# A change to a kernel

A Trainium2 kernel in Tile. Each change is traced through the code before it is run; then its result is given, and at the end why.

## The inputs

From the reference program:

~~~python
D_MODEL = 1024
BATCH = 1
SEQ = 1024
DEPTH = 1
N_MIXERS = 2
N_HYENA_LAYERS = (DEPTH + N_MIXERS - 1) // N_MIXERS
N_NA_LAYERS = DEPTH // N_MIXERS
GRID_W = 64
RMS_EPS = 1e-6
HY_SHORT_CONV = 3
HY_EMB_DIM = 33
HY_N_BANDS = (HY_EMB_DIM - 1) // 2
HY_FILTER_WIDTH = 64
HY_FAST_DECAY_PCT = 0.3
HY_SLOW_DECAY_PCT = 1.5
HY_DECAY_TARGET = 1e-2
NA_HEADS = 16
NA_HEAD_DIM = D_MODEL // NA_HEADS
NA_KH = 8
NA_KW = 16
FFN_HIDDEN = -(-8 * D_MODEL // (3 * 256)) * 256
kernel_name = "hybrid_hyena_natten_encoder"
_drawn_inputs = setup_inputs
def setup_inputs(seed: int = 0) -> dict:
    key = jax.random.key(seed)
    ks = iter(jax.random.split(key, 40))
    nrm = lambda shape, scale: scale * jax.random.normal(next(ks), shape, jnp.float32)
    D, F, NH, NN = D_MODEL, FFN_HIDDEN, N_HYENA_LAYERS, N_NA_LAYERS
    base_decay = jnp.abs(jnp.linspace(math.log(HY_DECAY_TARGET) / HY_SLOW_DECAY_PCT,
                                      math.log(HY_DECAY_TARGET) / HY_FAST_DECAY_PCT, D, dtype=jnp.float32))
    return {
        "x": nrm((BATCH, SEQ, D), 1.0),
        "norm_mix": 1.0 + nrm((DEPTH, D), 0.02),
        "norm_ffn": 1.0 + nrm((DEPTH, D), 0.02),
        "norm_final": 1.0 + nrm((D,), 0.02),
        "hy_w_in": nrm((NH, D, 3 * D), D ** -0.5),
        "hy_b_in": nrm((NH, 3 * D), 0.02),
        "hy_conv_w": nrm((NH, HY_SHORT_CONV, 3 * D), HY_SHORT_CONV ** -0.5),
        "hy_conv_b": nrm((NH, 3 * D), 0.02),
        "hy_f_w1": nrm((NH, HY_EMB_DIM, HY_FILTER_WIDTH), HY_EMB_DIM ** -0.5),
        "hy_f_b1": nrm((NH, HY_FILTER_WIDTH), 0.02),
        "hy_f_w2": nrm((NH, HY_FILTER_WIDTH, HY_FILTER_WIDTH), HY_FILTER_WIDTH ** -0.5),
        "hy_f_b2": nrm((NH, HY_FILTER_WIDTH), 0.02),
        "hy_f_w3": nrm((NH, HY_FILTER_WIDTH, HY_FILTER_WIDTH), HY_FILTER_WIDTH ** -0.5),
        "hy_f_b3": nrm((NH, HY_FILTER_WIDTH), 0.02),
        "hy_f_freq": 1.0 + nrm((NH, HY_FILTER_WIDTH), 0.02),
        "hy_f_wout": nrm((NH, HY_FILTER_WIDTH, 2 * D), HY_FILTER_WIDTH ** -0.5),
        "hy_decay": base_decay * (1.0 + nrm((NH, 2, D), 0.05)),
        "hy_skip": nrm((NH, D), 0.5),
        "hy_w_out": nrm((NH, D, D), D ** -0.5),
        "hy_b_out": nrm((NH, D), 0.02),
        "na_w_qkv": nrm((NN, D, 3 * D), D ** -0.5),
        "na_b_qkv": nrm((NN, 3 * D), 0.02),
        "na_rpb": nrm((NN, NA_HEADS, 2 * NA_KH - 1, 2 * NA_KW - 1), 0.02),
        "na_w_o": nrm((NN, D, D), D ** -0.5),
        "na_b_o": nrm((NN, D), 0.02),
        "ffn_w_gate": nrm((DEPTH, D, F), D ** -0.5),
        "ffn_w_up": nrm((DEPTH, D, F), D ** -0.5),
        "ffn_w_down": nrm((DEPTH, F, D), F ** -0.5),
    }
def setup_inputs(seed=0):
    import zlib
    import numpy as np
    out = dict(_drawn_inputs(seed))
    spreads = {}
    factors = {'norm_mix': 3.148,
     'norm_ffn': 12.898,
     'norm_final': 8.961,
     'hy_b_in': 3.52,
     'hy_conv_b': 3.364,
     'hy_f_b1': 8.0,
     'hy_f_b2': 8.0,
     'hy_f_b3': 8.0,
     'hy_f_freq': 8.0,
     'hy_decay': 3.354,
     'hy_b_out': 22.552}
    for name, (base, spread) in spreads.items():
        noise = np.random.default_rng([zlib.crc32(name.encode()), seed]).standard_normal(out[name].shape)
        drawn = base * np.exp(spread * noise) if base else spread * noise
        out[name] = __import__('jax').numpy.asarray(drawn.astype(out[name].dtype))
    for name, factor in factors.items():
        out[name] = (out[name] * factor).astype(out[name].dtype)
    return out
~~~

## The kernel

This version passes the check below. Parts that the changes do not touch are left out, as marked.

~~~python
from contextlib import ExitStack
import numpy as np
import concourse.bass as bass
import concourse.tile as tile
from concourse import mybir
from concourse.masks import make_identity
from concourse._compat import with_exitstack
F32 = mybir.dt.float32
F32R = mybir.dt.float32r
AF = mybir.ActivationFunctionType
ALU = mybir.AluOpType
AX = mybir.AxisListType
D = 1024
L = 1024
F = 2816
P = 128
NB = 8
TCKW = dict(schedule_with_timeline_sim=True)
POS = (0, 1, 3, 6, 4, 5, 7, 2)
KAPPA = float(np.sqrt(0.5))
EPS = 1e-6
MAGIC = 12582912.0
INV2PI = float(np.float32(1.0 / (2.0 * np.pi)))
PI_IN = float(np.nextafter(np.float32(np.pi), np.float32(0)))
# ... lines 25 to 55 left out
def packed(inputs, const):
    def diag2(w):
        n, c = w.shape
        o = np.zeros((2 * n, 2 * c), np.float32)
        o[:n, :c] = w
        o[n:, c:] = w
        return o
    def columns(v, n):
        return np.asarray(v).reshape(n, P).T
# ... lines 65 to 70 left out
    vec = [np.tile(np.asarray(inputs[k]).reshape(64), 2)[:, None] for k in
# ... lines 72 to 89 left out
def hyena_ffn_kernel(ctx: ExitStack, tc: tile.TileContext, a: dict, out: bass.AP):
    nc = tc.nc
    V, S, G, T = nc.vector, nc.scalar, nc.gpsimd, nc.tensor
    xv = a["x"][0].rearrange("(m j) d -> m j d", j=NB)
    ov = out[0].rearrange("(m j) d -> m j d", j=NB)
    TERMS = ((0, 0), (0, 1), (1, 0))
    sb = ctx.enter_context(tc.tile_pool(name="sb", bufs=1))
    ps = ctx.enter_context(tc.tile_pool(name="ps", bufs=2, space=bass.MemoryType.PSUM))
    def mm_psum(name):
        return ps.tile([P, 1024], F32, tag="mm", name=name)
    def cv_psum(name):
        return ps.tile([P, 1024], F32, tag="cv", name=name)
    def slot(tag, name, shape=(1024,), dt=F32):
        return sb.tile([P, *shape], dt, tag=tag, name=name)
    def small(name, *shape, tag=None, bufs=1, dt=F32):
        return sb.tile([P, *shape], dt, tag=tag or name, name=name, bufs=bufs)
    def load(dst, src):
        return nc.sync.dma_start(dst, src).ins
    def split(hi, lo, src, eng=None):
        S.copy(hi, src)
        (eng or V).tensor_tensor(lo, src, hi.bitcast(F32), ALU.subtract)
    u2 = [
        [slot(f"u{part}{th}", f"u{part}{th}", (NB, 512), F32R) for th in range(2)]
        for part in "hl"
    ]
    def gemm(pt, w, k, first, last, halves=(0, 1)):
        for ti, (wi, ui) in enumerate(TERMS):
            for h in halves:
                T.matmul(
                    pt[:, h * 512 : (h + 1) * 512],
                    w[wi],
                    u2[ui][h][:, k, :],
                    start=first and ti == 0,
                    stop=last and ti == len(TERMS) - 1,
                )
    def low_dma(hi, lo, src):
        S.activation(lo, hi.bitcast(F32), AF.Copy, scale=-1.0)
        G.dma_start(lo.bitcast(F32), src, accum_op=ALU.add)
    def split_dma(hi, lo, src):
        S.copy(hi, src)
        low_dma(hi, lo, src)
    def split_y(i, src, eng=None):
        for th in range(2):
            split(u2[0][th][:, i, :], u2[1][th][:, i, :], src[:, th * 512 : (th + 1) * 512], eng)
# ... lines 134 to 142 left out
    def rstd_of(ss, n, nm):
        w = small(nm, 32, tag=f"rs{n}", bufs=2)
        rt, r0, q = (w[:, i * n : (i + 1) * n] for i in range(3))
        S.activation(rt, ss, AF.Sqrt, bias=epst)
        return ss, rt, r0, q
    def rstd_rest(ss, rt, r0, q):
        V.reciprocal(r0, rt)
        V.scalar_tensor_tensor(q, ss, EPS, r0, ALU.add, ALU.mult)
        V.scalar_tensor_tensor(q, q, -0.5, r0, ALU.mult, ALU.mult)
        V.scalar_tensor_tensor(r0, q, 1.5, r0, ALU.add, ALU.mult)
        return r0
    w_raw, w_hl = {}, {}
    w_count = [0]
    def w_load(n, tag="wt"):
        wt = slot(tag, f"wt{n}", (NB, P))
        load(wt, a["hy_w_in"][0][:, n * P : (n + 1) * P].rearrange("(k p) c -> p k c", p=P))
        w_raw[n] = wt
    def w_high(n, tag=None):
        whl = slot(tag or f"whl{w_count[0] % 2}", f"whl{n}", (2, NB, P), F32R)
        w_count[0] += 1
        S.copy(whl[:, 0], w_raw[n])
        w_hl[n] = whl[:, 0], whl[:, 1]
    def w_low(n):
        low_dma(*w_hl[n], w_raw.pop(n))
    def w_split(n):
        w_high(n)
        w_low(n)
    z_psum = {}
    def project(n, ks, halves=(0, 1)):
        if n not in z_psum:
            z_psum[n] = mm_psum(f"z{n}")
        for k in ks:
            gemm(z_psum[n], [x[:, k, :] for x in w_hl[n]], k, k == 0, k == NB - 1, halves)
# ... lines 176 to 220 left out
    def idle_products(n):
        for _ in range(n):
            T.transpose(idle[:, 0:P], ident, ident)
    def spread_weight():
        for h in range(2):
            c = slice(h * 512, (h + 1) * 512)
            pt = cv_psum(f"gain{h}")
            T.matmul(pt[:, 0:512], rows[0:1, 1, 0:P], rows[0:1, 0, c], start=True, stop=True)
            V.tensor_scalar(gmix[:, c], pt[:, 0:512], 1.0, None, ALU.mult)
    xns, tps = {}, {}
    def square(j):
        S.activation(
            slot("sT", f"jk{j}"), xs[j], AF.Square, scale=1.0 / 32.0, accum_out=sums[:, j : j + 1]
        )
    rs = {}
    roots = {}
    def root(j, n=1):
        roots[j] = rstd_of(sums[:, j : j + n], n, f"ra{j}")
    def rstd(j, n=1):
        r = rstd_rest(*roots.pop(j))
        for q in range(n):
            rs[j + q] = r[:, q : q + 1]
    def scaled(j):
        xn = xns[j] = slot(("s0", "s1", "xz", "vz")[j % 4], f"xn{j}")
        V.scalar_tensor_tensor(xn, xs[j], rs[j], gmix, ALU.mult, ALU.mult)
    def turn_in(j):
        pt = (mm_psum if j in (0, 2) else cv_psum)(f"tp{j}")
        for k in range(NB):
            T.transpose(pt[:, k * P : (k + 1) * P], xns[j][:, k * P : (k + 1) * P], ident)
        tps[j] = pt.rearrange("p (k m) -> p k m", k=NB)
    def u_of(part, j):
        return u2[part][j // 4][:, :, j % 4 * P : (j % 4 + 1) * P]
    def u_high(j):
        S.copy(u_of(0, j), tps[j])
    def u_low(j):
        V.tensor_tensor(u_of(1, j), tps[j], u_of(0, j).bitcast(F32), ALU.subtract)
    def conv_params():
        bi, cw = cols[:, 0:24], [cols[:, 24 + 24 * i : 48 + 24 * i] for i in range(3)]
        V.tensor_tensor(beta, cw[0], cw[1], ALU.add)
        V.tensor_tensor(beta, beta, cw[2], ALU.add)
        V.tensor_tensor(beta, beta, bi, ALU.mult)
        V.tensor_tensor(beta, beta, cols[:, 96:120], ALU.add)
        V.scalar_tensor_tensor(edge[:, :, 0], cw[0], -1.0, bi, ALU.mult, ALU.mult)
        V.scalar_tensor_tensor(edge[:, :, 1], cw[2], -1.0, bi, ALU.mult, ALU.mult)
    mlp_psum = {}
    def half(t, li):
        return t[:, li // 2, li % 2 * 512 : (li % 2 + 1) * 512]
    def mlp_mm(li):
        pm = mlp_psum[li] = cv_psum(f"pmlp{li}")
        T.matmul(
            pm[:, 0:512],
            (w1, w2, w3)[li],
            feat if li == 0 else half(hnn, li - 1),
            start=True,
            stop=True,
        )
    def mlp_turns(li):
        ar = half(ark, li)
        V.tensor_scalar(ar, mlp_psum[li][:, 0:512], cols2[:, li + 1 : li + 2], turn, ALU.add, ALU.mult)
    def mlp_wrap(li):
        ar, kq = half(ark, li), half(ark, 3)
        V.tensor_scalar(kq, ar, MAGIC, None, ALU.add)
        V.scalar_tensor_tensor(ar, kq, MAGIC, ar, ALU.subtract, ALU.subtract)
    def mlp_sin(li):
        S.activation(half(hnn, li), half(ark, li), AF.Sin, scale=-2.0 * PI_IN)
    def both_mm():
        pm = mlp_psum[3] = cv_psum("pboth")
        for h in range(2):
            T.matmul(pm[:, h * 512 : (h + 1) * 512], both[:, h], half(hnn, 2), start=True, stop=True)
    def hs_parts():
        for h in range(2):
            c = slice(h * 512, (h + 1) * 512)
            pm = mlp_psum[3][:, c]
            S.copy(hs[:, c], pm)
            V.tensor_tensor(hs[64:128, c], pm[64:128], hs[64:128, c].bitcast(F32), ALU.subtract)
# ... lines 296 to 308 left out
    yd = ctx.enter_context(tc.tile_pool(name="yd", bufs=1, space=bass.MemoryType.DRAM))
    xb = yd.tile([P, NB, 1024], F32, tag="xb", name="xb")
    ydram = [yd.tile([P, 1024], F32, tag=f"yd{i}", name=f"yd{i}") for i in range(NB - 2)]
    def weights_of(n):
        return (cols[:, 24 + 24 * i + n : 25 + 24 * i + n] for i in range(3))
    def conv_base(z, n):
        _, w1_, _ = weights_of(n)
        S.activation(z, z_psum[n], AF.Identity, bias=beta[:, n : n + 1], scale=w1_)
    def conv_rest(z, n):
        w0, _, w2_ = weights_of(n)
# ... lines 319 to 329 left out
    def tap_buf():
        if not tap_bufs:
            two = slot("gg0", "taps", (2, 1024))
            tap_bufs.extend([two[:, 0], two[:, 1], slot("ct_g", "tap2")])
        n_tap[0] += 1
        return tap_bufs[(n_tap[0] - 1) % 3]
    second = {}
    def conv_dma(z, n, between=None):
        w0, _, w2_ = weights_of(n)
        pt = z_psum.pop(n)
        ta, tb = tap_buf(), tap_buf()
        S.activation(ta[:, 128:1024], pt[:, 0:896], AF.Copy, scale=w0)
        S.activation(ta[:, 1:128], pt[:, 896:1023], AF.Copy, scale=w0)
        S.copy(ta[:, 0:1], edge[:, n, 0:1])
        G.dma_start(z, ta, accum_op=ALU.add)
        if between:
            between()
        S.activation(tb[:, 0:896], pt[:, 128:1024], AF.Copy, scale=w2_)
        S.activation(tb[:, 896:1023], pt[:, 1:128], AF.Copy, scale=w2_)
        S.copy(tb[:, 1023:1024], edge[:, n, 1:2])
        second[n] = z, tb
    def second_tap(n):
        z, tb = second.pop(n)
        G.dma_start(z, tb, accum_op=ALU.add)
    def ab_tiles(tag, nm):
        ab = slot(tag, nm + "ab", (2, 2, 4, P))
        return ab[:, 0], ab[:, 1]
    def butterfly(av, bv, o, nm, packed=False):
# ... lines 358 to 361 left out
        of = o.rearrange("p r q c -> p (r q) c")
# ... lines 363 to 365 left out
        cc = ct[:, 0:4].rearrange("p (r q) c -> p r q c", r=2)
        uu, vv = ct[:, 4:6], ct[:, 6:8]
        d0, d1 = (3, 2) if packed else (2, 3)
        d1s = av[:, ::-1, d1]
        b2s = bv[:, ::-1, b2]
        steps = [
            (cc, av[:, :, 0:2], a23, ALU.add),
            (a23, av[:, :, 0:2], a23, ALU.subtract),
            (uu, bv[:, :, 1], bv[:, :, b3], om),
            (vv, bv[:, :, 1], bv[:, :, b3], op_),
            (o[:, :, 0], cc[:, :, 0], cc[:, :, 1], ALU.add),
# ... lines 377 to 380 left out
            (af[:, 1:5:3], bv[:, :, 0], b2s, ALU.subtract),
            (bf[:, 0:6:5], uu, vv[:, ::-1], ALU.add),
            (bf[:, 1:5:3], uu, vv[:, ::-1], ALU.subtract),
        ]
        for n, (dst, x, y, op) in enumerate(steps):
# ... lines 386 to 391 left out
    def run(steps, n=None):
        for x in steps:
            if x == n:
                return
    def first_level(pt, av, bv, r):
        ar, br = (t[:, r].rearrange("p j c -> p (j c)") for t in (av, bv))
        S.copy(br, pt[:, 512:1024])
        V.tensor_tensor(ar, pt[:, 0:512], br, ALU.add)
        V.tensor_tensor(br, pt[:, 0:512], br, ALU.subtract)
    F_ = {}
    fwq = slot("fwq", "fwq", (2, 2, 2, P), F32R)
    class Filter:
        def __init__(f, i):
            f.i = i
            c = slice(i * P, (i + 1) * P)
            f.fw = small(f"fw{i}", 2, P, tag="fw")
            f.dc = small(f"dc{i}", 2, P, tag="dc", bufs=2)
            src = a["hy_f_wout"][0].rearrange("k (h d) -> k h d", h=2)[:, :, c]
            load(f.fw[0:64], src)
            load(f.fw[64:128], src)
            load(f.dc, a["hy_decay"][0][:, c].partition_broadcast(P))
            F_[i] = f
        def ready(f):
            i = f.i
            f.fwh, f.fwl = fwq[:, i % 2, 0], fwq[:, i % 2, 1]
            S.copy(f.fwh, f.fw)
            S.activation(f.dc, f.dc, AF.Abs)
            f.hw = slot("hw", f"hw{i}", (NB, 2, P))
        def window(f, j):
            S.activation(f.hw[:, j], f.dc, AF.Exp, scale=negt[:, j : j + 1])
        def low(f):
            V.tensor_tensor(f.fwl, f.fw, f.fwh.bitcast(F32), ALU.subtract)
        def windows(f):
            f.ready()
            f.low()
            for j in range(NB):
                f.window(j)
# ... lines 429 to 439 left out
        def taps(f):
            for hf in range(2):
                hv = f.hw[:, 4 * hf : 4 * hf + 4].rearrange("p j h c -> p (j h c)")
                V.tensor_tensor(hv, f.ph[hf], hv, ALU.mult)
            V.memset(f.hw[0:1, 0, 1, :], 0.0)
# ... lines 445 to 454 left out
        def first(f, r):
            if r == 0:
                f.av, f.bv = ab_tiles("ab_g", f"g{f.i}")
            first_level(f.pg[r], f.av, f.bv, r)
        def butterfly(f):
            f.gg = slot("gg1", f"gg{f.i}", (2, NB, P))
            return butterfly(f.av, f.bv, f.gg, f"g{f.i}")
        def absolute(f):
            f.hv = f.hw.rearrange("p j h c -> p (j h c)")
            S.activation(f.hv, f.hv, AF.Abs)
        def norm(f):
            f.l1 = l1s[:, f.i % 2]
            for n in (1024, 512, 256):
                V.tensor_tensor(f.hv[:, 0:n], f.hv[:, 0:n], f.hv[:, n : 2 * n], ALU.add)
            V.tensor_tensor(f.l1, f.hv[:, 0:128], f.hv[:, 128:256], ALU.add)
# ... lines 470 to 473 left out
    def x1_base(b):
        z = blocks[b]
        z.xz = slot("xz", f"xz{b}")
        conv_base(z.xz, 8 + b)
    def x1_rest(b):
        conv_rest(blocks[b].xz, 8 + b)
    def v_conv(b, between=None):
        z = blocks[b]
        z.vz = slot("vz", f"vz{b}")
        conv_base(z.vz, 16 + b)
        conv_dma(z.vz, 16 + b, between)
    def x0_conv(b, last=False):
        z = blocks[b]
        z.x0 = slot("vz" if last else "x0", f"x0{b}")
        conv_base(z.x0, b)
        if last:
            conv_rest(z.x0, b)
        else:
            conv_dma(z.x0, b)
    def signal(b):
        z = blocks[b]
        z.s = slot(f"s{b % 2}", f"sig{b}")
        V.tensor_tensor(z.s, z.vz, z.xz, ALU.mult)
    def turn_signal(b):
        z = blocks[b]
        z.pst = cv_psum(f"pst{b}")
        for j in range(NB):
            T.transpose(z.pst[:, j * P : (j + 1) * P], z.s[:, j * P : (j + 1) * P], ident)
    def turned_signal(b):
        z = blocks[b]
        z.sT = slot("sT", f"sT{b}", (NB, P))
        S.copy(z.sT.rearrange("p j c -> p (j c)"), z.pst)
    def forward_mm(b):
        z = blocks[b]
        z.pp = []
        for r in range(2):
            pt = cv_psum(f"pp{b}_{r}")
            for j in range(NB):
                T.matmul(
                    pt[:, j * P : (j + 1) * P], fwd[r][:, j, :], z.sT[:, j, :], start=True, stop=True
                )
            z.pp.append(pt)
    def forward_first(b, r):
        z = blocks[b]
        if r == 0:
            z.av, z.bv = ab_tiles("ab_d", f"s{b}")
        first_level(z.pp[r], z.av, z.bv, r)
    def forward_rest(b):
        z = blocks[b]
        z.ss = slot("ss", f"ss{b}", (2, NB, P))
        return butterfly(z.av, z.bv, z.ss, f"s{b}")
    def pointwise(b):
        z, gg = blocks[b], F_[b].gg
        z.cr = slot("cr", f"cr{b}", (2, NB, P))
        V.tensor_tensor(z.cr, z.ss[:, 0:1].broadcast_to([P, 2, NB, P]), gg[:, ::-1], ALU.mult)
        V.tensor_tensor(z.ss[:, 0], z.ss[:, 1], gg[:, 0], ALU.mult)
        V.scalar_tensor_tensor(z.ss[:, 1], z.ss[:, 1], -1.0, gg[:, 1], ALU.mult, ALU.mult)
        V.tensor_tensor(z.cr, z.cr, z.ss, ALU.add)
    def inverse(b):
        z = blocks[b]
        av, bv = ab_tiles("ab_d", f"y{b}")
        V.tensor_tensor(av, z.cr[:, :, 0:4], z.cr[:, :, 4:8], ALU.add)
        V.tensor_tensor(bv, z.cr[:, :, 0:4], z.cr[:, :, 4:8], ALU.subtract)
        z.vv = slot("cr", f"vv{b}", (2, NB, P))
        run(butterfly(av, bv, z.vv, f"y{b}", packed=True))
    def inverse_mm(b):
        z = blocks[b]
        z.pn = cv_psum(f"pn{b}")
        T.matmul(z.pn[:, 0:1], F_[b].l1, ones, start=True, stop=True)
        z.py = cv_psum(f"py{b}")
        for j in range(NB):
            o = z.py[:, j * P : (j + 1) * P]
            T.matmul(o, z.vv[:, 1, POS[j], :], inv[:, 0, j, :], start=True, stop=False)
            T.matmul(o, z.vv[:, 0, POS[j], :], inv[:, 1, j, :], start=False, stop=True)
    def skip_scale(b):
        s = blocks[b].s
        S.activation(s, s, AF.Copy, scale=cols2[:, 4 + b : 5 + b])
    def scale_of(b):
        z = blocks[b]
        z.rn = small(f"rn{b}", 1, tag="rn", bufs=2)
        V.reciprocal(z.rn, z.pn[:, 0:1])
    def finish(b):
        z = blocks[b]
        if not hasattr(z, "rn"):
            scale_of(b)
        V.scalar_tensor_tensor(z.s, z.py, z.rn, z.s, ALU.mult, ALU.add)
    def gate(b):
        z = blocks[b]
        V.tensor_tensor(z.s, z.s, z.x0, ALU.mult)
        if b < NB - 2:
            load(ydram[b], z.s)
        else:
            split_y(b, z.s)
    def x_plus_bias(j):
        load(xb[:, j], xv[:, j, :])
    def add_bias(j):
        G.dma_start(xb[:, j], a["hy_b_out"].partition_broadcast(P)[:, 0, :], accum_op=ALU.add)
    def first_half(n, ti):
        piece(n, 0, 512, ti)
# ... lines 573 to 681 left out
    conv_params()
    F_[0].low()
    hs_parts()
    z0 = blocks[0]
# ... lines 686 to 691 left out
    F_[0].window(4)
    F_[0].window(5)
    F_[0].window(6)
    F_[0].window(7)
    conv_rest(z0.vz, 16)
    second_half(8, 1)
    second_half(8, 2)
    first_half(8, 2)
    def period(b):
        nxt = b + 1 < NB
        f = F_[b]
        f.taps_mm()
        x1_base(b)
        f.taps()
        early, late = (17 + b, b) if nxt else (b, None)
        project(early, (0, 1))
        if b > 0:
            second_tap(b - 1)
        x1_rest(b)
        signal(b)
        f.spectrum_mm()
        f.first(0)
        if nxt:
            w_split(b)
            w_load(9 + b)
        turn_signal(b)
        f.first(1)
        turned_signal(b)
        project(early, (2,))
        f.absolute()
        steps = f.butterfly()
        run(steps, 4)
        forward_mm(b)
        forward_first(b, 0)
        forward_first(b, 1)
        project(early, range(3, NB))
        run(steps)
        f.norm()
        if b > 0:
            skip_scale(b - 1)
            inverse_mm(b - 1)
        if nxt:
            w_split(9 + b)
            if 1 <= b <= 4:
                x_plus_bias(2 * b - 2)
                x_plus_bias(2 * b - 1)
            Filter(b + 1)
            v_conv(b + 1)
            project(b, range(NB))
        run(forward_rest(b))
        if b > 0:
            finish(b - 1)
        if nxt:
            n2 = 18 + b if b + 2 < NB else b + 1
            w_load(n2)
            F_[b + 1].windows()
            second_tap(17 + b)
        pointwise(b)
        if b > 0:
            gate(b - 1)
        inverse(b)
        if nxt:
            w_split(n2)
            if 1 <= b <= 4:
                add_bias(2 * b - 2)
                add_bias(2 * b - 1)
            if b + 2 < NB:
                w_load(b + 1)
            x0_conv(b)
            project(9 + b, range(NB))
    for b in range(NB - 1):
        period(b)
    wo = a["hy_w_out"][0].rearrange("(k p) d -> p k d", p=P)
    wo_slots = (("whl0", "gg0", "fwd01", "ab_g"), ("hw", "gg1", "ss", "ab_d"))
    wos = [[None] * 4, [None] * 4]
    wo_raw = {}
    def wo_load(h, q, tag):
        raw = wo_raw[h, q] = slot(tag, f"wo{h}{q}", (2, 512))
        load(raw, wo[:, 2 * q : 2 * q + 2, h * 512 : (h + 1) * 512])
    def wo_split(h, q):
        hl = slot(wo_slots[h][q], f"wohl{h}{q}", (2, 2, 512), F32R)
        split_dma(hl[:, 0], hl[:, 1], wo_raw.pop((h, q)))
        wos[h][q] = hl[:, 0], hl[:, 1]
    yrs = {}
    def y_load(k, t):
        yrs[k] = t
        load(t, ydram[k])
    def y_high(k):
        for th in range(2):
            S.copy(u2[0][th][:, k, :], yrs[k][:, th * 512 : (th + 1) * 512])
    def y_low(k):
        for th in range(2):
            low_dma(u2[0][th][:, k, :], u2[1][th][:, k, :], yrs[k][:, th * 512 : (th + 1) * 512])
    def out_mm(o, h, j, k, terms=range(len(TERMS))):
        th, m = divmod(j, 4)
        for ti in terms:
            yi, wi = TERMS[ti]
            T.matmul(
                o,
                u2[yi][th][:, k, m * P : (m + 1) * P],
                wos[h][k // 2][wi][:, k % 2, :],
                start=(k == 0 and ti == 0),
                stop=(k == NB - 1 and ti == len(TERMS) - 1),
            )
    PAIRS = [(j, j + 4) for j in range(4)]
    po = []
    def out_part(m, ks, terms=range(len(TERMS))):
        for k in ks:
            for q, j in enumerate(PAIRS[m]):
                out_mm(po[m][:, q * 512 : (q + 1) * 512], 0, j, k, terms)
    x1_tags = ("x0", "s0", "xz", "sT", "ct_g", "ct_d", "s1", "vz")
    x1 = {}
    def x1_load(j):
        x1[j] = slot(x1_tags[j], f"x1{j}")
        load(x1[j], xb[:, j])
    b, f = NB - 1, F_[NB - 1]
    f.taps_mm()
    x1_base(b)
    f.taps()
    project(b, (0, 1))
    second_tap(b - 1)
    wo_load(0, 0, "wt")
    wo_split(0, 0)
    y_load(0, slot("hs", "yr0"))
    x1_rest(b)
    signal(b)
    wo_load(0, 1, "xz")
    wo_load(0, 2, "wt")
    y_load(1, slot("ct_g", "yr1"))
    f.spectrum_mm()
    f.first(0)
    turn_signal(b)
    f.first(1)
    turned_signal(b)
    project(b, (2,))
    steps = f.butterfly()
    run(steps, 4)
    wo_split(0, 1)
    forward_mm(b)
    forward_first(b, 0)
    forward_first(b, 1)
    project(b, range(3, NB))
    run(steps)
    y_load(2, slot("fwd2", "yr2"))
    y_load(3, slot("sT", "yr3"))
    wo_split(0, 2)
    f.absolute()
    skip_scale(b - 1)
    f.norm()
    inverse_mm(b - 1)
    scale_of(b - 1)
    x0_conv(b, True)
    wo_load(0, 3, "xz")
    yr45 = slot("whl1", "yr45", (2, 1024))
    y_load(4, yr45[:, 0])
    y_load(5, yr45[:, 1])
    wo_load(1, 0, "wt")
    po += [mm_psum("po00"), mm_psum("po01"), cv_psum("po02")]
    for k in range(6):
        y_high(k)
        y_low(k)
        for m in range(3):
            out_part(m, (k,), (0, 1))
    wo_split(0, 3)
    run(forward_rest(b))
    pointwise(b)
    for k in range(6):
        for m in range(3):
            out_part(m, (k,), (2,))
    finish(b - 1)
    gate(b - 1)
    wo_split(1, 0)
    x1_load(4)
    gffn = slot("fwd2", "gffn")
    load(gffn, a["norm_ffn"].partition_broadcast(P)[:, 0, :])
    x1_load(2)
    x1_load(3)
    wo_load(1, 1, "whl1")
    x1_load(0)
    x1_load(1)
    inverse(b)
    skip_scale(b)
    wo_load(1, 2, "wt")
    wo_load(1, 3, "hs")
    wo_split(1, 1)
    x1_load(5)
    out_part(0, (6,), (0, 2))
    out_part(1, (6,), (0, 2))
    out_part(0, (6,), (1,))
    inverse_mm(b)
    out_part(1, (6,), (1,))
    out_part(2, (6,))
    finish(b)
    gate(b)
    wo_split(1, 2)
    x1_load(7)
    x1_load(6)
    po.append(cv_psum("po03"))
    out_part(3, range(7))
    wo_split(1, 3)
    S.sqrt(warm, ones)
    NF = F // P
    NP = NF // 2
    HD = [yd.tile([P, NP, 512], F32, tag=f"hd{i}", name=f"hd{i}") for i in range(7)]
    X1D = [yd.tile([P, 1024], F32, tag=f"xd{j}", name=f"xd{j}") for j in range(NB)]
    wg, wu, wd = a["ffn_w_gate"][0], a["ffn_w_up"][0], a["ffn_w_down"][0]
    def store(dst, src):
        G.dma_start(dst, src)
    sq2a = small("sq2", NB, 2)
    sq2 = [sq2a[:, j] for j in range(NB)]
    def x1_half(j, h, o):
        c = slice(h * 512, (h + 1) * 512)
        V.tensor_tensor(x1[j][:, c], x1[j][:, c], o, ALU.add)
        S.activation(
            slot("junk", f"jq{j}{h}", (512,)),
            x1[j][:, c],
            AF.Square,
            scale=1.0 / 32.0,
            accum_out=sq2[j][:, h : h + 1],
        )
        load(X1D[j][:, c], x1[j][:, c])
    for m in range(4):
        out_part(m, (NB - 1,))
        for q, j in enumerate(PAIRS[m]):
            x1_half(j, 0, po[m][:, q * 512 : (q + 1) * 512])
    hyena.close()
    tops, rqs = {}, {}
    def t_op(nm, hi_tag, lo_tags):
        hi = slot(hi_tag, f"{nm}h", (4, 512), F32R)
        if len(lo_tags) == 1:
            lo = [slot(lo_tags[0], f"{nm}l", (4, 512), F32R)]
        else:
            lo = [slot(t, f"{nm}l{i}", (2, 512), F32R) for i, t in enumerate(lo_tags)]
        tops[nm] = (hi, lo)
    def norm_begin(j):
        w = rqs[j] = small(f"rq{j}", 32, tag="rs1", bufs=2)
        V.scalar_tensor_tensor(w[:, 0:1], sq2[j][:, 1:2], EPS, sq2[j][:, 0:1], ALU.add, ALU.add)
        S.sqrt(w[:, 1:2], w[:, 0:1])
    def norm_end(j):
        sc, rt, r0, q = (rqs[j][:, i : i + 1] for i in range(4))
        V.reciprocal(r0, rt)
        V.scalar_tensor_tensor(q, sc, -0.5, r0, ALU.mult, ALU.mult)
        V.tensor_tensor(q, q, r0, ALU.mult)
        V.scalar_tensor_tensor(r0, q, 1.5, r0, ALU.add, ALU.mult)
        for h in range(2):
            d = x1[j][:, h * 512 : (h + 1) * 512]
            V.scalar_tensor_tensor(d, d, r0, gffn[:, h * 512 : (h + 1) * 512], ALU.mult, ALU.mult)
    def normed(j):
        norm_begin(j)
        norm_end(j)
    def turned(j):
        pt = cv_psum(f"tp{j}")
        for k in range(NB):
            T.transpose(pt[:, k * P : (k + 1) * P], x1[j][:, k * P : (k + 1) * P], ident)
        return pt.rearrange("p (k m) -> p k m", k=NB)
    def cols_of(m):
        return slice(m * P, (m + 1) * P)
    def top_left(m, pt):
        ms = cols_of(m)
        S.copy(u2[0][0][:, :, ms], pt)
        S.copy(x1[m].rearrange("p (k m) -> p k m", k=NB), pt)
        return lambda: V.tensor_tensor(
            u2[1][0][:, :, ms], pt, u2[0][0][:, :, ms].bitcast(F32), ALU.subtract
        )
    class Right:
        def __init__(t, m, pt):
            t.m, t.ms, t.pt = m, cols_of(m), pt
            if m < 3:
                tt = slot("inv", f"tt{m}", (4, 4, P))
                t.t3, t.t2, t.t1, t.t4 = (tt[:, i] for i in range(4))
            else:
                ta, tb = slot("s1", "tta", (2, 4, P)), slot("xz", "ttb", (2, 4, P))
                t.t3, t.t2, t.t1, t.t4 = ta[:, 0], ta[:, 1], tb[:, 0], tb[:, 1]
            t.left = x1[m].rearrange("p (i k m) -> p i k m", i=2, k=4)
            t.b12, t.b22 = pt[:, 0:4], pt[:, 4:8]
        def sums12(t):
            S.copy(t.t3, t.b12)
            V.tensor_tensor(t.t1, t.b12, t.left[:, 0], ALU.subtract)
            V.tensor_tensor(t.t2, t.b22, t.t1, ALU.subtract)
        def sum3(t):
            V.tensor_tensor(t.t3, t.b22, t.t3, ALU.subtract)
        def sum4(t):
            V.tensor_tensor(t.t4, t.left[:, 1], t.t2, ALU.subtract)
        def high(t, nm):
            S.copy(tops[nm][0][:, :, t.ms], t.src(nm))
        def src(t, nm):
            return {"T1": t.t1, "T2": t.t2, "T3": t.t3}[nm]
        def low(t, nm, eng):
            hi, lo = tops[nm]
            n = 4 // len(lo)
            for x, l in enumerate(lo):
                ks = slice(x * n, (x + 1) * n)
                if eng is None:
                    low_dma(hi[:, ks, t.ms], l[:, :, t.ms], t.src(nm)[:, ks])
                else:
                    eng.tensor_tensor(
                        l[:, :, t.ms], t.src(nm)[:, ks], hi[:, ks, t.ms].bitcast(F32), ALU.subtract
                    )
        def part(t, nm, eng):
            t.high(nm)
            t.low(nm, eng)
        def t4_high(t):
            S.copy(u2[0][1][:, 0:4, t.ms], t.t4)
        def t4_low(t, eng):
            hi, lo = (u2[x][1][:, 0:4, t.ms] for x in range(2))
            if eng is None:
                low_dma(hi, lo, t.t4)
            else:
                eng.tensor_tensor(lo, t.t4, hi.bitcast(F32), ALU.subtract)
        def b22_high(t):
            S.copy(u2[0][1][:, 4:8, t.ms], t.b22)
        def b22_low(t):
            V.tensor_tensor(
                u2[1][1][:, 4:8, t.ms], t.b22, u2[0][1][:, 4:8, t.ms].bitcast(F32), ALU.subtract
            )
    def top_sums(m, pt):
        t = Right(m, pt)
        t.sums12()
        t.sum3()
        t.part("T2", V)
        t.sum4()
        t.part("T3", G)
        t.part("T1", G)
        t.t4_high()
        t.t4_low(G)
        t.b22_high()
        return t.b22_low
    def b_op(nm):
        if nm in tops:
            hi, lo = tops[nm]
            n = 4 // len(lo)
            return lambda k: (hi[:, k, :], lo[k // n][:, k % n, :])
        th, k0 = {"B11": (0, 0), "B21": (0, 4), "B22": (1, 4), "T4": (1, 0)}[nm]
        return lambda k: (u2[0][th][:, k0 + k, :], u2[1][th][:, k0 + k, :])
    OPS = ("fwd2", "vz", "s1", "sT", "xz")
    RAW = ("x0", "ct_g", "s0", "ct_d")
    n_op, n_raw, n_unit = [0], [0], [0]
    def w_op(nm, src):
        t = slot(OPS[n_op[0] % len(OPS)], nm, (2, 4, P), F32R)
        n_op[0] += 1
        split(t[:, 0], t[:, 1], src)
        return t
    class Unit:
        def __init__(u, i, w, nm):
            u.nm, u.early = f"{nm}{i}", {}
            raw = []
            for kh in range(2):
                r = slot(RAW[n_raw[0] % 4], f"{nm}r{i}{kh}", (4, 256))
                n_raw[0] += 1
                load(
                    r,
                    w[kh * 512 : (kh + 1) * 512, i * 256 : (i + 1) * 256].rearrange(
                        "(k p) f -> p k f", p=P
                    ),
                )
                raw.append(r)
            u.a11, u.a21 = raw[0][:, :, 0:P], raw[0][:, :, P : 2 * P]
            u.a12, u.a22 = raw[1][:, :, 0:P], raw[1][:, :, P : 2 * P]
        def begin(u, early=False):
            n = n_unit[0] % 2
            n_unit[0] += 1
            u.s_tag = ("ab_d", "ss")[n]
            if not early:
                u.sum_tiles()
            u.uu = slot(("gg1", "hw")[n], f"{u.nm}u", (3, 512))
            ab, u.dc = mm_psum(f"{u.nm}ab"), cv_psum(f"{u.nm}dc")
            u.pa, u.pb, u.pd, u.pc = ab[:, 0:512], ab[:, 512:1024], u.dc[:, 0:512], u.dc[:, 512:1024]
        def sum_tiles(u):
            t = slot(u.s_tag, f"{u.nm}s", (4, 4, P))
            u.s = [t[:, q] for q in range(4)]
        def split_sum_tiles(u):
            ta, tb = slot("fwq", f"{u.nm}sa", (2, 4, P)), slot(u.s_tag, f"{u.nm}sb", (2, 4, P))
            u.s = [ta[:, 0], ta[:, 1], tb[:, 0], tb[:, 1]]
        def product(u, pt, x, src, bn, first, t=None, ks=range(4)):
            t = w_op(f"{u.nm}{x}", src) if t is None else t
            b = b_op(bn)
            for k in ks:
                for ti, (wi, ui) in enumerate(TERMS):
                    T.matmul(
                        pt,
                        t[:, wi, k, :],
                        b(k)[ui],
                        start=first and k == 0 and ti == 0,
                        stop=k == 3 and ti == len(TERMS) - 1,
                        skip_group_check=not first,
                    )
        def p1(u, t=None):
            u.product(u.pa, "a", u.a11, "B11", True, t)
        def p1_out(u):
            S.copy(u.uu[:, 0], u.pa)
        def p2(u, t=None, ks=range(4)):
            u.product(u.pa, "b", u.a12, "B21", False, t, ks)
        def sum1(u):
            V.tensor_tensor(u.s[0], u.a21, u.a22, ALU.add)
        def sum2(u):
            V.tensor_tensor(u.s[1], u.s[0], u.a11, ALU.subtract)
        def sums(u):
            u.sum1()
            u.sum2()
        def sum3(u):
            V.tensor_tensor(u.s[2], u.a11, u.a21, ALU.subtract)
        def sum4(u):
            V.tensor_tensor(u.s[3], u.a12, u.s[1], ALU.subtract)
        def middle(u, early=False):
            if not early:
                u.product(u.pb, "f", u.s[1], "T2", True)
                V.tensor_tensor(u.uu[:, 1], u.uu[:, 0], u.pb, ALU.add)
                u.sum3()
                u.product(u.pc, "g", u.s[2], "T3", True)
            V.tensor_tensor(u.uu[:, 2], u.uu[:, 1], u.pc, ALU.add)
            u.product(u.pd, "e", u.s[0], "T1", True)
        def end_products(u, out):
            V.tensor_tensor(out[:, 2], u.uu[:, 2], u.pd, ALU.add)
            u.product(u.pc, "d", u.a22, "T4", False, u.early.get("d"))
            u.product(u.pd, "c", u.s[3], "B22", False)
        def end_sums(u, out):
            u2b = u.uu[:, 1:2].broadcast_to([P, 2, 512])
            V.tensor_tensor(out[:, 0:2], u2b, u.dc.rearrange("p (q c) -> p q c", q=2), ALU.add)
        def end(u, out, early=False):
            if not early:
                u.sum4()
            u.end_products(out)
            u.end_sums(out)
    seq = (0, 4, 1, 5, 2, 3, 6, 7)
    turns, late = {}, []
    def turn(j):
        turns[j] = turned(j)
    def post(j):
        late.append(top_left(j, turns[j]) if j < 4 else top_sums(j % 4, turns[j]))
    def post_late():
        while late:
            late.pop(0)()
    def early_op(t, src):
        split_dma(t[:, 0], t[:, 1], src)
        return t
    with tc.manual_schedule(
        engines={mybir.EngineType.PE, mybir.EngineType.DVE, mybir.EngineType.Activation}
    ):
        pts = {}
        for n, j in enumerate(seq):
            if n % 4 < 2:
                pts[n % 2] = mm_psum(f"po1{n}")
            hf = n // 2 % 2
            o = pts[n % 2][:, hf * 512 : (hf + 1) * 512]
            for k in range(NB):
                out_mm(o, 1, j, k)
            if n == 1:
                t_op("T1", "ab_g", ("gg0",))
                t_op("T2", "cr", ("fwd01",))
                t_op("T3", "whl1", ("hs", "wt"))
            if 1 <= n <= 6:
                turn(seq[n - 1])
            if n == 7:
                turn(6)
                pq = slot("ss", "pq", (2, 2, 4, P), F32R)
                early_op(pq[:, 0], ug.a12)
                S.copy(pq[:, 1, 0], uu_.a12)
            x1_half(j, 1, o)
            if n < 7:
                post_late()
                if n == 6:
                    ug.sum2()
                normed(j)
            if 1 <= n <= 6:
                post(seq[n - 1])
            if n == 3:
                ug = Unit(0, wg, "wg")
            if n == 4:
                uu_ = Unit(0, wu, "wu")
                pre = slot("whl0", "pre", (2, 2, 4, P), F32R)
                early_op(pre[:, 0], ug.a11)
            if n == 5:
                early_op(pre[:, 1], uu_.a11)
                ug.s_tag = "ab_d"
                ug.split_sum_tiles()
                ug.sum1()
            if n == 6:
                post_late()
        ug.begin(True)
        uu_.begin(True)
        ug.sum3()
        norm_begin(7)
        low_dma(pq[:, 1, 0], pq[:, 1, 1], uu_.a12)
        r6 = Right(2, turns[6])
        r6.sums12()
        norm_end(7)
        r6.high("T2")
        r6.b22_high()
        r6.high("T1")
        r6.low("T1", None)
        ug.p1(pre[:, 0])
        uu_.p1(pre[:, 1])
        r6.sum3()
        r6.low("T2", V)
        ug.p1_out()
        ug.early = {"f": w_op("wg0f", ug.s[1])}
        turn(7)
        r6.sum4()
        r6.high("T3")
        r6.low("T3", None)
        r6.b22_low()
        r7 = Right(3, turns[7])
        r7.sums12()
        r6.t4_high()
        r6.t4_low(None)
        uu_.p1_out()
        r7.sum3()
        ug.p2(pq[:, 0])
        uu_.p2(pq[:, 1], (0, 1))
        r7.part("T2", V)
        ug.early["g"] = w_op("wg0g", ug.s[2])
        r7.part("T3", V)
        r7.part("T1", V)
        r7.sum4()
        ug.early["e"] = w_op("wg0e", ug.s[0])
        ug.product(ug.pb, "f", None, "T2", True, ug.early["f"])
        r7.t4_high()
        r7.b22_high()
        r7.t4_low(V)
        V.tensor_tensor(ug.uu[:, 1], ug.uu[:, 0], ug.pb, ALU.add)
        r7.b22_low()
        ug.product(ug.pc, "g", None, "T3", True, ug.early["g"])
        uu_.p2(pq[:, 1], (2, 3))
        V.tensor_tensor(ug.uu[:, 2], ug.uu[:, 1], ug.pc, ALU.add)
        ug.product(ug.pd, "e", None, "T1", True, ug.early["e"])
        ug.early["d"] = w_op("wg0d", ug.a22)
        ug.sum4()
        uu_.sum_tiles()
        uu_.sums()
        uu_.early["f"] = w_op("wu0f", uu_.s[1])
        ug.early["c"] = w_op("wg0c", ug.s[3])
        uu_.sum3()
        uu_.early["g"] = w_op("wu0g", uu_.s[2])
        g0 = slot("inv", "g0", (4, 512))
        ug.product(ug.pc, "d", None, "T4", False, ug.early["d"])
        V.tensor_tensor(g0[:, 3], ug.uu[:, 2], ug.pd, ALU.add)
        uu_.product(uu_.pb, "f", None, "T2", True, uu_.early["f"])
        S.activation(g0[:, 0], ug.pa, AF.Silu)
        uu_.sum4()
        V.tensor_tensor(uu_.uu[:, 1], uu_.uu[:, 0], uu_.pb, ALU.add)
        ug.product(ug.pd, "c", None, "B22", False, ug.early["c"])
        ug.end_sums(g0[:, 1:4])
        uu_.product(uu_.pc, "g", None, "T3", True, uu_.early["g"])
    held = []
    def pair(i, ug=None, uu_=None):
        early = ug is not None
        g = g0 if early else slot("inv", f"g{i}", (4, 512))
        if not early:
            ug = Unit(i, wg, "wg")
            ug.begin()
            ug.p1()
            ug.p1_out()
            ug.sums()
            ug.middle()
            ug.p2()
            S.activation(g[:, 0], ug.pa, AF.Silu)
            ug.end(g[:, 1:4])
        S.activation(g[:, 1:4], g[:, 1:4], AF.Silu)
        if not early:
            uu_ = Unit(i, wu, "wu")
            uu_.begin()
            uu_.p1()
            uu_.p1_out()
            uu_.sums()
            uu_.middle()
            uu_.p2()
        else:
            uu_.middle(True)
        uc = slot("whl0", f"uc{i}", (3, 512))
        V.tensor_tensor(g[:, 0], g[:, 0], uu_.pa, ALU.mult)
        uu_.end(uc, early)
        V.tensor_tensor(g[:, 1:4], g[:, 1:4], uc, ALU.mult)
        inner(i, g, store)
    def inner(i, g, put):
        a11, a21, a12, a22 = (g[:, q] for q in range(4))
        sx = slot("whl0", f"sx{i}", (3, 512))
        put(HD[0][:, i, :], a11)
        put(HD[1][:, i, :], a12)
        put(HD[3][:, i, :], a22)
        V.tensor_tensor(sx[:, 0], a21, a22, ALU.add)
        V.tensor_tensor(a21, a11, a21, ALU.subtract)
        V.tensor_tensor(sx[:, 1], sx[:, 0], a11, ALU.subtract)
        V.tensor_tensor(sx[:, 2], a12, sx[:, 1], ALU.subtract)
        put(HD[4][:, i, :], sx[:, 0])
        put(HD[5][:, i, :], sx[:, 1])
        put(HD[6][:, i, :], a21)
        put(HD[2][:, i, :], sx[:, 2])
    def last_pair(i):
        g = slot("inv", f"g{i}", (4, 512))
        ug, uu = Unit(i, wg, "wg"), Unit(i, wu, "wu")
        ug.begin()
        uu.begin()
        ug.p1()
        ug.p1_out()
        ug.sums()
        tf = w_op(f"{ug.nm}f", ug.s[1])
        uu.p1()
        uu.p1_out()
        ug.product(ug.pb, "f", None, "T2", True, tf)
        V.tensor_tensor(ug.uu[:, 1], ug.uu[:, 0], ug.pb, ALU.add)
        ug.sum3()
        ug.product(ug.pc, "g", ug.s[2], "T3", True)
        V.tensor_tensor(ug.uu[:, 2], ug.uu[:, 1], ug.pc, ALU.add)
        ug.p2()
        S.activation(g[:, 0], ug.pa, AF.Silu)
        ug.product(ug.pd, "e", ug.s[0], "T1", True)
        uu.sums()
        uu.product(uu.pb, "f", uu.s[1], "T2", True)
        V.tensor_tensor(uu.uu[:, 1], uu.uu[:, 0], uu.pb, ALU.add)
        ug.end(g[:, 1:4])
        S.activation(g[:, 1:4], g[:, 1:4], AF.Silu)
        uu.sum3()
        uu.product(uu.pc, "g", uu.s[2], "T3", True)
        V.tensor_tensor(uu.uu[:, 2], uu.uu[:, 1], uu.pc, ALU.add)
        uu.p2()
        V.tensor_tensor(g[:, 0], g[:, 0], uu.pa, ALU.mult)
        uu.product(uu.pd, "e", uu.s[0], "T1", True)
        uc = slot("whl0", f"uc{i}", (3, 512))
        uu.end(uc)
        V.tensor_tensor(g[:, 1:4], g[:, 1:4], uc, ALU.mult)
        inner(i, g, lambda *x: held.append(x))
    ctx.enter_context(tc.manual_schedule(engines={mybir.EngineType.SP}))
    for i in range(NP - 1):
        pair(i, *((ug, uu_) if i == 0 else ()))
    with tc.manual_schedule(engines={mybir.EngineType.PE}):
        last_pair(NP - 1)
    wds = []
    for t, n in (
        ("cr", 1), ("fwd01", 1), ("whl1", 1), ("ab_g", 1), ("gg0", 1), ("uh0", 2), ("ul0", 2), ("uh1", 2),
    ):
        tl = slot(t, f"wd{len(wds)}", (n, 4, 512))
        wds += [tl[:, q] for q in range(n)]
    B11, B12, B21, B22 = range(4)
    behind = []
    def load_quad(x, i, put=load):
        f, d = divmod(x, 2)
        put(wds[i][:, x], wd[i * 256 + f * P : i * 256 + (f + 1) * P, d * 512 : (d + 1) * 512])
    y1t = slot("ul1", "y1t", (4, 1024))
    y1 = [y1t[:, j] for j in range(4)]
    def load_y1(r, c, put=load):
        for q in range(4):
            j, cs = 4 * r + q, slice(c * 512, (c + 1) * 512)
            put(y1[j][:, cs], X1D[j][:, cs])
    for i in range(NP):
        load_quad(B11, i)
        if i == 4:
            load(*held.pop(0))
    for x in held:
        load(*x)
    for i in range(NP):
        load_quad(B12, i)
        if i == 3:
            load_y1(0, 0)
    SETS = (
        (("gg1",), ("ab_d",)),
        (("hw",), ("ss",)),
        (("inv",), ("whl0",)),
        (("x0", "ct_g"), ("s0", "ct_d")),
    )
    HRAW = ("hs", "wt", "fwd2", "s1")
    n_b = [0]
    BATCH = [(i, min(2, NP - i)) for i in range(0, NP, 2)]
    def hi_lo(tags, nm):
        if len(tags) == 1:
            t = slot(tags[0], nm, (2, 2, 512), F32R)
            return t[:, 0], t[:, 1]
        return tuple(slot(t, nm + t, (2, 512), F32R) for t in tags)
    def operands(nm, hx, wsrc, i, n):
        b = n_b[0]
        n_b[0] += 1
        c = (0, 3, 1, 0, 3, 1)[b] if b < 6 else (b - 1) % 3
        hr = slot(HRAW[b % len(HRAW)], f"hr{nm}{i}", (2, 512))
        store(hr[:, 0:n], HD[hx][:, i : i + n, :])
        for _ in range(2):
            if behind and b >= 12:
                behind.pop(0)()
        ho = hi_lo(SETS[c][0], f"ho{nm}{i}")
        split(ho[0][:, 0:n], ho[1][:, 0:n], hr[:, 0:n])
        wo_ = hi_lo(SETS[c][1], f"wo{nm}{i}")
        for q in range(n):
            split(wo_[0][:, q], wo_[1][:, q], wsrc(i + q))
        return ho, wo_
    def mms(pt, ho, wo_, q, n, fresh, first, last):
        for x in range(n):
            for ti, (hi_, wi) in enumerate(TERMS):
                T.matmul(
                    pt,
                    ho[hi_][:, x, q * P : (q + 1) * P],
                    wo_[wi][:, x, :],
                    start=fresh and first and x == 0 and ti == 0,
                    stop=last and x == n - 1 and ti == len(TERMS) - 1,
                    skip_group_check=not fresh,
                )
    def product2(nm, banks, hx, wsrc, fresh, done, held=0):
        late = len(BATCH) - held
        for bi, (i, n) in enumerate(BATCH[:late]):
            ho, wo_ = operands(nm, hx, wsrc, i, n)
            for q in range(4):
                mms(banks[q], ho, wo_, q, n, fresh, bi == 0, bi == len(BATCH) - 1)
        rest = [(operands(nm, hx, wsrc, i, n), n) for i, n in BATCH[late:]]
        with ExitStack() as order:
            if held:
                order.enter_context(
                    tc.manual_schedule(
                        engines={
                            mybir.EngineType.PE,
                            mybir.EngineType.DVE,
                            mybir.EngineType.Activation,
                        }
                    )
                )
            for q in (0, 2, 1, 3) if held else range(4):
                for x, ((ho, wo_), n) in enumerate(rest):
                    mms(banks[q], ho, wo_, q, n, fresh, False, x == len(rest) - 1)
                done(q)
    def four(fn, nm):
        ts = [fn(f"{nm}{x}") for x in range(2)]
        return [ts[q // 2][:, q % 2 * 512 : (q % 2 + 1) * 512] for q in range(4)]
    def add(dst, x, y):
        V.tensor_tensor(dst, x, y, ALU.add)
    def into(banks, r, c, then=None):
        def done(q):
            d = y1[4 * r + q][:, c * 512 : (c + 1) * 512]
            add(d, d, banks[q])
            if then:
                then(q)
        return done
    def wq(x):
        return lambda i: wds[i][:, x]
    def less(dst, x, y):
        def src(i):
            w = wds[i]
            V.tensor_tensor(w[:, dst], w[:, x], w[:, y], ALU.subtract)
            return w[:, dst]
        return src
    sqs = small("sqs", 8)
    def square(j, c, e):
        S.activation(
            slot("junk", f"jf{j}{c}", (512,)),
            y1[j][:, c * 512 : (c + 1) * 512],
            AF.Square,
            scale=1.0 / 32.0,
            accum_out=e,
        )
    def right(j):
        d = y1[j][:, 512:1024]
        square(j, 1, sqs[:, j : j + 1])
        V.tensor_tensor(d, d, gfin[:, 512:1024], ALU.mult)
    def scale(j):
        w = small(f"rf{j}", 5, tag="rsf", bufs=2)
        e, sc, rt, r0, q = (w[:, i : i + 1] for i in range(5))
        square(j, 0, e)
        V.scalar_tensor_tensor(sc, e, EPS, sqs[:, j : j + 1], ALU.add, ALU.add)
        S.sqrt(rt, sc)
        V.reciprocal(q, rt)
        V.scalar_tensor_tensor(q, sc, q, rt, ALU.mult, ALU.add)
        V.reciprocal(r0, q)
        a, b = y1[j][:, 0:512], y1[j][:, 512:1024]
        S.activation(b, b, AF.Copy, scale=r0)
        V.scalar_tensor_tensor(a, a, r0, gfin[:, 0:512], ALU.mult, ALU.mult)
        (S if j == NB - 1 else nc.sync).dma_start(ov[:, j, 512:1024], b)
        load(ov[:, j, 0:512], a)
# ... lines 1454 to 1465 left out
    def later(*x):
        behind.append(lambda: store(*x))
# ... lines 1468 to 1470 left out
    by = four(cv_psum, "by")
# ... lines 1472 to 1475 left out
    by = four(cv_psum, "bz")
    product2("p2", by, 1, wq(B21), True, into(by, 0, 0, scale))
    product2("p4", bx, 3, less(B21, B21, B12), False, into(bx, 1, 0, lambda q: scale(4 + q)), 3)
_INS = [
    "x", "norm_mix", "norm_ffn", "norm_final", "hy_w_in", "hy_f_wout", "hy_decay", "hy_w_out",
    "hy_b_out", "ffn_w_gate", "ffn_w_up", "ffn_w_down",
]
def kernel(**inputs):
# ... lines 1484 to 1491 left out
    for name, arr in data.items():
        key = f"in_{name}_dram"
        arrays[key] = arr
        args[name] = nc.dram_tensor(
            key, arr.shape, mybir.dt.from_np(arr.dtype), kind="ExternalInput"
        ).ap()
    out = nc.dram_tensor("out_0_dram", (1, L, D), F32, kind="ExternalOutput").ap()
# ... lines 1499 to 1503 left out
~~~

## The check

Each version is built for the chip and then run in the instruction-level simulator with its race detector on. The run must end, and the outputs must be finite and agree with the reference within bounds. A version can fail by a data race, a semaphore race, a deadlock, NaN or inf, wrong values, a read of memory that it has not written, or a refusal by the build. The simulator fills memory that was never written with NaN and refuses most reads of bytes that still belong to an earlier tile. Tile gives a tile its slot at its first write; tiles of one tag take their slots in the order in which the code first writes them, while other ready work may be reordered; a deadlock over slots is found when the kernel is built.

## Change 1, to the kernel above

~~~diff
--- before.py
+++ after.py
@@ -889,6 +889,7 @@
     po.append(cv_psum("po03"))
     out_part(3, range(7))
     wo_split(1, 3)
+    S.activation(gffn, gffn, AF.Copy, scale=2.0)
     S.sqrt(warm, ones)
     NF = F // P
     NP = NF // 2
@@ -929,10 +930,9 @@
         S.sqrt(w[:, 1:2], w[:, 0:1])
     def norm_end(j):
         sc, rt, r0, q = (rqs[j][:, i : i + 1] for i in range(4))
-        V.reciprocal(r0, rt)
-        V.scalar_tensor_tensor(q, sc, -0.5, r0, ALU.mult, ALU.mult)
-        V.tensor_tensor(q, q, r0, ALU.mult)
-        V.scalar_tensor_tensor(r0, q, 1.5, r0, ALU.add, ALU.mult)
+        V.reciprocal(q, rt)
+        V.scalar_tensor_tensor(q, sc, q, rt, ALU.mult, ALU.add)
+        V.reciprocal(r0, q)
         for h in range(2):
             d = x1[j][:, h * 512 : (h + 1) * 512]
             V.scalar_tensor_tensor(d, d, r0, gffn[:, h * 512 : (h + 1) * 512], ALU.mult, ALU.mult)
@@ -964,10 +964,14 @@
                 t.t3, t.t2, t.t1, t.t4 = ta[:, 0], ta[:, 1], tb[:, 0], tb[:, 1]
             t.left = x1[m].rearrange("p (i k m) -> p i k m", i=2, k=4)
             t.b12, t.b22 = pt[:, 0:4], pt[:, 4:8]
-        def sums12(t):
+        def copy3(t):
             S.copy(t.t3, t.b12)
+        def sums2(t):
             V.tensor_tensor(t.t1, t.b12, t.left[:, 0], ALU.subtract)
             V.tensor_tensor(t.t2, t.b22, t.t1, ALU.subtract)
+        def sums12(t):
+            t.copy3()
+            t.sums2()
         def sum3(t):
             V.tensor_tensor(t.t3, t.b22, t.t3, ALU.subtract)
         def sum4(t):
@@ -1147,6 +1151,8 @@
                 early_op(pq[:, 0], ug.a12)
                 S.copy(pq[:, 1, 0], uu_.a12)
             x1_half(j, 1, o)
+            if n == 5:
+                early_op(pre[:, 0], ug.a11)
             if n < 7:
                 post_late()
                 if n == 6:
@@ -1159,7 +1165,6 @@
             if n == 4:
                 uu_ = Unit(0, wu, "wu")
                 pre = slot("whl0", "pre", (2, 2, 4, P), F32R)
-                early_op(pre[:, 0], ug.a11)
             if n == 5:
                 early_op(pre[:, 1], uu_.a11)
                 ug.s_tag = "ab_d"
@@ -1189,26 +1194,29 @@
         r6.sum4()
         r6.high("T3")
         r6.low("T3", None)
+        uu_.p1_out()
+        ug.p2(pq[:, 0])
+        uu_.p2(pq[:, 1], (0, 1))
+        r7 = Right(3, turns[7])
+        r7.sums2()
+        r7.high("T2")
+        r7.copy3()
+        r7.low("T2", V)
+        r7.sum3()
+        ug.early["g"] = w_op("wg0g", ug.s[2])
+        r7.part("T3", V)
         r6.b22_low()
-        r7 = Right(3, turns[7])
-        r7.sums12()
+        r7.high("T1")
         r6.t4_high()
         r6.t4_low(None)
-        uu_.p1_out()
-        r7.sum3()
-        ug.p2(pq[:, 0])
-        uu_.p2(pq[:, 1], (0, 1))
-        r7.part("T2", V)
-        ug.early["g"] = w_op("wg0g", ug.s[2])
-        r7.part("T3", V)
-        r7.part("T1", V)
+        r7.low("T1", V)
+        ug.product(ug.pb, "f", None, "T2", True, ug.early["f"])
+        V.tensor_tensor(ug.uu[:, 1], ug.uu[:, 0], ug.pb, ALU.add)
         r7.sum4()
         ug.early["e"] = w_op("wg0e", ug.s[0])
-        ug.product(ug.pb, "f", None, "T2", True, ug.early["f"])
         r7.t4_high()
         r7.b22_high()
         r7.t4_low(V)
-        V.tensor_tensor(ug.uu[:, 1], ug.uu[:, 0], ug.pb, ALU.add)
         r7.b22_low()
         ug.product(ug.pc, "g", None, "T3", True, ug.early["g"])
         uu_.p2(pq[:, 1], (2, 3))
~~~

### Trace

1. The diff, in order.
- After `wo_split(1, 3)`: an in-place ScalarE Copy doubles `gffn` (tag `fwd2`, [128,1024] fp32).
- `norm_end`: new arithmetic on columns 0 to 3 of the `rq{j}` tile.
- `Right`: `sums12` splits into `copy3` (t3) and `sums2` (t1, t2).
- `early_op(pre[:, 0], ug.a11)` (tag `whl0`) moves from the end of n == 4 to n == 5, after `x1_half` and before `post_late`.
- Tail of the manual block: `uu_.p1_out`, `ug.p2` and part of `uu_.p2` move ahead of r7. r7 runs `sums2` before `copy3`. `r6.b22_low` and `r6.t4_high/low` move later. Product "f" and its DVE sum move ahead of `r7.sum4`. Tags include `s1`, `xz`, `cr`, `fwd01`, `whl1`, `gg0`, and the cv and mm PSUM tiles.

2. Does the new norm give the same value? Let sc = mean square + eps and rt ≈ sqrt(sc). The old code took r0 = 1/rt, then r0·(1.5 − 0.5·sc·r0²). The new code takes q = 1/rt, then q = sc·q + rt, which is 2·sqrt(sc) after one Heron step, then r0 = 1/q = 0.5/sqrt(sc). With sc = 4, rt = 2: q = 0.5, q = 4, r0 = 0.25, half of 0.5. The row is then multiplied by r0·gffn, and `scale=2.0` on gffn restores the factor exactly. A relative error e in rt leaves about e²/2, so the sqrt table's error vanishes here. Nothing becomes zero, since sc is at least 1e-6.

3. Are the operands legal? `V.scalar_tensor_tensor(q, sc, q, rt, ALU.mult, ALU.add)` has two [P,1] fp32 inputs and a pointer scalar, all from one tile at start partition 0, so the quadrant hang cannot arise. The output equals the scalar's address; that is one element per partition, with nothing later to read it stale. q is written by `V.reciprocal(q, rt)`, and rt by `norm_begin`. The same-engine dependencies go through tracked tiles, so Tile waits on them.

4. Is gffn doubled exactly once, before every read? Its load precedes the new line. The readers are the `norm_end` calls: n = 0 to 6 through `normed(j)`, then `norm_end(7)`. All come later in the code and touch the same tile, so each is a read after write. `OPS[0]` is `fwd2`: the first `w_op` is "wg0f", written after `norm_end(7)`. No printed line reads gffn after that or expects it undoubled.

5. Does `pre[:, 0]` still have its slot and its source? The tile() call stays at n == 4, and its first write is now at n == 5, ahead of `early_op(pre[:, 1], ...)`. The previous `whl0` tile is `wohl00`, read by the h = 0 products, all before the loop. The source a11 lies in raw tile `x0`, loaded by `Unit(0, wg)` at n == 3; its predecessor x1[0] was last read by `top_sums(0)` at n == 2. The name `ug` exists by n == 5. The consumer `ug.p1(pre[:, 0])` comes after the loop.
Could ScalarE, held to code order, stall there in a cycle? It waits for a load that depends on work of n ≤ 2 and for the readers of `wohl00`, all before the loop. `post_late` at n == 5 is DVE work, and nothing in the chain waits for it.

6. Does r7 read any value before it is written? `sums2`: t1 = b12 − left[0], t2 = b22 − t1. Neither uses t3. `high("T2")` reads t2. `copy3` sets t3 = b12, `low("T2", V)` reads t2 and the high part, then `sum3` makes t3 = b22 − t3, then T3 is split. Every value is as before. `high("T1")` and `low("T1", V)` read t1 with nothing overwriting it between.

7. r7's slots: `tta` in `s1` and `ttb` in `xz`. x1[6] (`s1`) was last read by `turn(6)` at n == 7. x1[2] (`xz`) is r6.left, read by `r6.sums12` and `r6.sum4`, both earlier. Later users: "wg0g" takes `vz`, x1[7], read by `turn(7)` before. "wg0e" takes `s1`; tta's readers are T2, T3 and `r7.sum4`, and the new order keeps `sum4` just ahead of "wg0e". "wg0d" takes `sT`, x1[3], whose last reader is `r7.sum4`. "wu0f" takes `xz` after `r7.t4_low(V)` and T1's low. No tag gets a successor ahead of its predecessor's last reader.

8. The cv ring has two slots. First writes run tp3, tp6, tp7, ug.dc, uu_.dc. tp7 needs tp3 released; `post_late` at n == 6 issues its last reader. ug.dc is first written by product "g" and needs tp6 free: its last reader is now `r6.b22_low`, moved down but still ahead of "g". Does that DVE instruction wait on "g"? It needs tp6 and `r6.b22_high`, both earlier. uu_.dc is first written by the closing product "g" of uu_, after `r7.b22_low`. So no slot cycle forms.

9. Products moved in the text: the PE order stays turn(7), `ug.p2`, `uu_.p2` (0, 1), "f", "g". `ug.p2` accumulates into pa after `ug.p1_out` has read it; `uu_.p2` follows `uu_.p1_out`, which the diff keeps first. They read B21 from `u2[..][0]`, complete after the left halves. "f" reads T2 over all 512 columns: r6 and r7 high and low are all issued before. "g" reads T3, whose r6 part (low by DMA) and r7 part precede it. T1 is read by "e", later than `r7.low("T1", V)`.

10. The earlier DVE sum reads `ug.uu[:, 0]` (from `p1_out`) and pb. DVE now waits for "f", and "f" waits only for T2 lows issued earlier on DVE; `sum4` behind it feeds nothing in "f". `start` in "f" clears only pb's bank; pa's open p2 group lies in the tile's other 2 KiB bank, so its bits survive.

11. `r6.t4_high` and `t4_low(None)` write columns 256 to 383 of u2 th = 1. t4 came from `r6.sum4`; its reader "d" is later. r6's tile in `inv` is replaced by g0, whose first write follows all of these, so the accumulating DMA's read of t4 is a tracked predecessor. The ScalarE preload of lo with −hi precedes that DMA on the same tile.

12. Forecast. The riskiest changes are the halved rstd, closed by the one doubling of gffn ahead of all its reads, and the late `r6.b22_low`, closed by its place before `ug.product(ug.pc, "g", ...)`. The partly omitted functions are not altered here. No fault was found, so the version should pass.

Verdict before the run: it passes the check (chance of passing: 94 in 100).

### Result

The version passed the check. It also gave the right result on a Trainium2 chip.

## Why change 1 passed

A near version deadlocked:

~~~text
DeadlockException: Deadlock detected!
Tile wgr11_4616 (needed by I-4617, InstDMACopy from kernel.py::107) is waiting for a slot of tag 'ct_g' of pool 'sb' (bufs=1); all of that tag's slots are held by wgr01_4093.
Tile wg1s_4618 (needed by I-4656, InstTensorTensor from kernel.py::1096) is waiting for a slot of tag 'ab_d' of pool 'sb' (bufs=1); all of that tag's slots are held by wg0sb_4219.
Tile ttb_4403 (needed by I-4404, InstTensorTensor from kernel.py::970) is waiting for a slot of tag 'xz' of pool 'sb' (bufs=1); all of that tag's slots are held by x12_3672.
If the tiles on a line above must be live at the same time, raise bufs= for their tag or give some of them another tag.
[cut]
~~~

From that version to this one:

~~~diff
--- before.py
+++ after.py
@@ -1192,4 +1192,5 @@
         ug.early = {"f": w_op("wg0f", ug.s[1])}
         turn(7)
+        r6.sum4()
         r6.high("T3")
         r6.low("T3", None)
@@ -1206,5 +1207,4 @@
         r7.part("T3", V)
         r6.b22_low()
-        r6.sum4()
         r7.high("T1")
         r6.t4_high()
~~~

The order that could most easily break is on tag `xz`, which has one slot (`bufs=1`). `x1[2]` holds it, and r6's `t.left` is a view of that tile, so `r6.sum4()` is its last reader. The next tile is `ttb`, whose first write is t1 in `r7.sums2()`. Both are DVE instructions inside `tc.manual_schedule` with DVE listed, so code order is kept there.

In this version `r6.sum4()` stands right after `turn(7)`, before `r7 = Right(3, turns[7])`. The slot is therefore free when `ttb` needs it.

The near version had `r6.sum4()` after `r6.b22_low()`, behind `r7.sums2()`. The write then waits for a slot that only a later instruction on the same ordered engine can release. The message names this pair: `ttb_4403`, needed by I-4404, waits for tag `xz` held by `x12_3672`. The `ct_g` line (`wgr01_4093`) and the `ab_d` line (`wg0sb_4219`) are likely later work stuck behind it; the message does not link them.

The deciding rule comes from the code's one-slot tag and fixed order, and the message confirms it. The halved `r0` is cancelled by the single doubling of `gffn` before every `norm_end`. The chip run of the passing version was also right.

The trace in hindsight. The forecast was right. Step 7 decided it: x1[2] is "read by `r6.sums12` and `r6.sum4`, both earlier" than `ttb`, exactly the order the near version lost.

Step 10 has two false statements. "pa's open p2 group": `ug.p2(pq[:, 0])` runs k = 0 to 3 and stops before "f"; the open group is `uu_.p2(pq[:, 1], (0, 1))`, in uu_'s own tile. "“f” waits only for T2 lows issued earlier on DVE": it also reads the T2 highs from ScalarE and "wg0f", all issued earlier, so no cycle follows.

The pass settles the build's doubts in steps 5 and 8, the moved `early_op` and the cv ring, and supports step 2's arithmetic. The left-out functions carried no step.

To carry over. When instructions that first write a tile of a one-slot tag, or that use the tag's previous tile, move within a manually ordered block, find the last use of the previous tile, through views such as `t.left` too, and, where that use and the first write are on one ordered engine, check that the use still comes first there.
